# A change to a kernel

A Trainium2 kernel in raw Bass. Each change is traced through the code before it is run; then its result is given, and at the end why.

## The inputs

From the reference program:

~~~python
D_MODEL = 1024
BATCH = 1
SEQ = 1024
DEPTH = 1
DEC_BATCH = 8
DEC_SEQ = 1
PAST_LEN = 2048
PAGE_SIZE = 128
HEAD_DIM = 64
N_Q_HEADS = 8
N_KV_HEADS = 2
GQA_GROUP = N_Q_HEADS // N_KV_HEADS
ATTN_WIDTH = N_Q_HEADS * HEAD_DIM
KV_WIDTH = N_KV_HEADS * HEAD_DIM
WINDOW = 128
ROT_DIM = HEAD_DIM // 4
ROPE_THETA = 500000.0
N_REC_HEADS = 4
REC_DK = 128
REC_DV = 128
REC_WIDTH = N_REC_HEADS * REC_DK
REC_VWIDTH = N_REC_HEADS * REC_DV
REC_CHUNK = 64
MIX_WIDTH = ATTN_WIDTH + REC_VWIDTH
IN_SIZES = (ATTN_WIDTH, KV_WIDTH, KV_WIDTH, REC_WIDTH, REC_WIDTH, REC_VWIDTH, REC_VWIDTH)
IN_WIDTH = sum(IN_SIZES)
SPLIT_POINTS = tuple(int(s) for s in np.cumsum(IN_SIZES)[:-1])
D_FF = -(-8 * D_MODEL // (3 * 256)) * 256
EPS = 1e-6
kernel_name = 'hymba_swa_sink_hgrn2_decode_step'
F32 = jnp.float32
_drawn_inputs = setup_inputs
def setup_inputs(seed: int = 0) -> dict:
    key = jax.random.key(seed)
    ks = jax.random.split(key, 20)
    w_keep = min(WINDOW, PAST_LEN)
    nrm = jax.random.normal
    return {
        'x_prompt': nrm(ks[0], (BATCH, SEQ, D_MODEL), F32),
        'x_sample': nrm(ks[1], (DEC_BATCH, DEC_SEQ, D_MODEL), F32),
        'cache_k_win': nrm(ks[2], (DEPTH, DEC_BATCH, w_keep, N_KV_HEADS, HEAD_DIM), F32),
        'cache_v_win': nrm(ks[3], (DEPTH, DEC_BATCH, w_keep, N_KV_HEADS, HEAD_DIM), F32),
        'state_hgrn': 0.5 * nrm(ks[4], (DEPTH, DEC_BATCH, N_REC_HEADS, REC_DK, REC_DV), F32),
        'w_in': nrm(ks[5], (DEPTH, D_MODEL, IN_WIDTH), F32) * D_MODEL ** -0.5,
        'w_out': nrm(ks[6], (DEPTH, MIX_WIDTH, D_MODEL), F32) * MIX_WIDTH ** -0.5,
        'w_gate': nrm(ks[7], (DEPTH, D_MODEL, D_FF), F32) * D_MODEL ** -0.5,
        'w_up': nrm(ks[8], (DEPTH, D_MODEL, D_FF), F32) * D_MODEL ** -0.5,
        'w_down': nrm(ks[9], (DEPTH, D_FF, D_MODEL), F32) * D_FF ** -0.5,
        'norm_pre_mix': 1.0 + 0.02 * nrm(ks[10], (DEPTH, D_MODEL), F32),
        'norm_post_mix': 1.0 + 0.02 * nrm(ks[11], (DEPTH, D_MODEL), F32),
        'norm_pre_ffn': 1.0 + 0.02 * nrm(ks[12], (DEPTH, D_MODEL), F32),
        'norm_post_ffn': 1.0 + 0.02 * nrm(ks[13], (DEPTH, D_MODEL), F32),
        'attn_sinks': nrm(ks[14], (DEPTH, N_Q_HEADS), F32),
        'rec_lb': 0.5 * nrm(ks[15], (DEPTH + 1, REC_WIDTH), F32),
        'rec_out_norm': 1.0 + 0.02 * nrm(ks[16], (DEPTH, N_REC_HEADS, REC_DV), F32),
    }
def setup_inputs(seed=0):
    import zlib
    import numpy as np
    out = dict(_drawn_inputs(seed))
    spreads = {}
    factors = {'norm_post_mix': 3.39,
     'norm_pre_ffn': 3.478,
     'norm_post_ffn': 4.751,
     'attn_sinks': 3.609,
     'rec_out_norm': 3.352}
    for name, (base, spread) in spreads.items():
        noise = np.random.default_rng([zlib.crc32(name.encode()), seed]).standard_normal(out[name].shape)
        drawn = base * np.exp(spread * noise) if base else spread * noise
        out[name] = __import__('jax').numpy.asarray(drawn.astype(out[name].dtype))
    for name, factor in factors.items():
        out[name] = (out[name] * factor).astype(out[name].dtype)
    return out
~~~

## The kernel

This version passes the check below. Parts that the changes do not touch are left out, as marked.

~~~python
import math
import numpy as np
import concourse.bass as bass
from concourse import mybir
F32 = mybir.dt.float32
F32R = mybir.dt.float32r
U8 = mybir.dt.uint8
ALU = mybir.AluOpType
ACT = mybir.ActivationFunctionType
AX = mybir.AxisListType
P = 128
DM = 1024
SEQ, DECB = 1024, 8
ROWS = SEQ + DECB
KT = DM // P
HD, NQ, NKV = 64, 8, 2
GRP = NQ // NKV
WIN = 128
# ... lines 19 to 21 left out
CH = 3
# ... lines 23 to 32 left out
NEG = -1.0e30
# ... lines 34 to 45 left out
RG = 3
# ... lines 47 to 60 left out
HALF = ROWS // 2
OSLOTS = QUADS * NOUT
HALVES = FT // 2
EARLY = 8
NEED_MIX = (2, 4, 6, 6)
DR, DH = 4, 4
# ... lines 67 to 77 left out
COPY_AT = {v: n + 1 for n, v in enumerate(COPIED)}
# ... lines 79 to 81 left out
ADD_AT = {v: n + 1 for n, v in enumerate(ADDED)}
# ... lines 83 to 86 left out
PIX = {v: n for n, v in enumerate(PRODS)}
# ... lines 88 to 90 left out
JIX = {v: n for n, v in enumerate(JOBS)}
# ... lines 92 to 103 left out
    earlier = [v for v in JOBS[:n] if ring(v) == ring(job)]
# ... lines 105 to 113 left out
READ_AT = {v: n + 1 for n, v in enumerate(READS)}
PIECES = ("11", "22", "12", "21")
GATE_AT = {v: n + 1 for n, v in enumerate(v for v in READS if v[0] in PIECES and v[1] % 2 == 0)}
HIDDEN_AT = {v: n + 1 for n, v in enumerate(v for v in READS if v[0] in PIECES and v[1] % 2)}
# ... lines 118 to 136 left out
PRE_MIX, POST_MIX, PRE_FFN, POST_FFN = range(4)
def rows_of(i):
    return (P * i, P if i < NBLK else DECB)
def shape_constants():
    ident = np.eye(P, dtype=np.float32)
    half = ROT // 2
    q = WIN + np.arange(WIN)[:, None]
    k = np.arange(2 * WIN)[None, :]
    band = (k <= q) & (q - k < WIN)
    amask = np.where(band, 0.0, NEG).astype(np.float32)
# ... lines 147 to 152 left out
    cos, sin = np.ones((P, ROWS), np.float32), np.zeros((P, ROWS), np.float32)
    for b in range(0, P, HD):
        for d in range(ROT):
            cos[b + d], sin[b + d] = np.cos(ang[d % half]), np.sin(ang[d % half]) * (-1 if d < half else 1)
    return {"c_ident": ident, "c_amask": amask, "c_lmask": lmask, "c_cos": cos, "c_sin": sin}
def build(nc, t_in, t_out):
    base = (nc.sbuf_base + 31) // 32 * 32
    end = nc.sbuf_top // 32 * 32
    def at(name, shape, dt, offset):
        size = math.prod(shape[1:]) * (1 if dt == U8 else 4)
        assert offset + size <= end, (name, offset + size - end)
        return nc.alloc_sbuf_tensor_at(name, shape, dt, offset=offset), (offset + size + 31) // 32 * 32
    o = base
    act_hi, o = at("act_hi", [P, KT, ROWS], F32R, o)
    act_lo, o = at("act_lo", [P, KT, ROWS], F32R, o)
    at_mix = o
    mix, o = at("mix", [P, KT, ROWS], F32, o)
# ... lines 170 to 182 left out
    orow = small("orow", [P, 2, HD])
# ... lines 184 to 207 left out
    sinkc = small("sinkc", [DECB * NQ, 1])
    sst = small("sst", [P, 8])
    lmask, o = at("lmask", [P, LEVELS, P], U8, o)
# ... lines 211 to 217 stand in the diff
    r_q, o = at("r_q", [P, ROWS], F32, o)
    r_f, o = at("r_f", [P, ROWS], F32, o)
    at_th = o
    th, o = at("th", [P, 2, CW], F32, o)
    r0, o = at("r0", [P, ROWS], F32, o)
    at_att = o
    sm, o = at("sm", [P, 2, 2 * WIN], F32, o)
    prob, o = at("prob", [P, 2, 2 * WIN], F32, o)
    pt, o = at("pt", [P, 4, P], F32, o)
    amask, o = at("amask", [P, 2 * WIN], F32, o)
# ... lines 228 to 237 left out
    cos, oo = at("cos", [P, ROWS], F32, at_krow)
    sin, oo = at("sin", [P, ROWS], F32, oo)
    kwin, oo = at("kwin", [P, P], F32, at_krow - 2 * 4096)
    kn_s, _ = at("kn_s", [DECB, P], F32, oo)
    lmask32, oo = at("lmask32", [P, LEVELS, P], F32, at_krow - 4096 + 32)
    assert oo <= at_krow
    xr = [at(f"xr{i}", [P, DM], F32, offset)[0] for i, offset in enumerate((at_hq, at_hg, at_hg + 4096))]
# ... lines 245 to 251 stand in the diff
        return mix[:, k, cols(c)]
    vs, oo = at("vs", [P, DECB, P], F32, at_att)
    px, oo = at("px", [DECB * NQ, P], F32, oo)
# ... lines 255 to 260 left out
    ib, _ = at("ib", [P, DECB, P], F32, region + 8256)
# ... lines 262 to 267 left out
    s4_hi, _ = at("s4_hi", [P, 4, HALF], F32R, at_s4)
    mix_r, _ = at("mix_r", [P, KT, ROWS], F32R, at_mix)
# ... lines 270 to 280 left out
    e_buf, _ = at("e_buf", [P, HALF], F32, o)
# ... lines 282 to 285 left out
    f_buf, _ = at("f_buf", [P, 512], F32, at_sqs + piece_bytes)
    v1s = [at(f"v1_{i}", [P, HALF], F32, offset)[0] for i, offset in enumerate(v1_at)]
    rawx, _ = at("rawx", [P, 2, KT, P], F32, at_z1 + 4 * piece_bytes)
# ... lines 289 to 297 left out
    p_late, _ = at("p_late", [P, HALF], F32, v1_at[6])
    p_pq, _ = at("p_pq", [P, HALF], F32, at_pq)
    p_z2, _ = at("p_z2", [P, HALF], F32, at_z2)
# ... lines 301 to 310 left out
    a_ring, _ = at("a_ring", [P, DH, 2, HALF], F32R, region)
    b_ring = [(w_hi[:, (2 + n) % 4, 0:4].rearrange("p k n -> p (k n)"), w_lo[:, (2 + n) % 4, 0:4].rearrange("p k n -> p (k n)"))
              for n in range(DH)]
    act_hi32, _ = at("act_hi32", [P, KT, ROWS], F32, base)
    act_lo32, _ = at("act_lo32", [P, KT, ROWS], F32, base + 4 * KT * ROWS)
# ... lines 316 to 323 left out
    t_lo, _ = at("t_lo", [P, HALVES, 512], F32R, at_rawx + 2 * 4096)
# ... lines 325 to 330 left out
    def a_first(m):
        return (slice(None), m, slice(HALF, ROWS)) if m < 8 else (slice(None), m - 8, slice(0, HALF))
# ... lines 333 to 341 left out
    h_d = nc.dram_tensor("h_scratch", (FT, P, ROWS), F32).ap()
    hs_d = nc.dram_tensor("h_sums", (len(SUMS), HALVES, P, HALF), F32).ap()
    td_d = nc.dram_tensor("w_sums", (len(WSUMS), HALVES, P, 512), F32).ap()
    pair = [nc.alloc_psum_tensor(f"pair{i}", [P, 2, 512], F32) for i in range(4)]
    bank = [pair[i // 2][:, i % 2, :] for i in range(8)]
    J = [bank[0], bank[1]]
    BS, BP, BO, BR = bank[2], bank[3], bank[4], bank[5]
    BL = [bank[6], bank[7]]
    JB = [bank[n] for n in FIRST_BANKS]
    def unit_bank(u):
        return (JB[u] if u < len(JB) else J[u % 2])[:, 0:CW]
    def state(c):
        return states[:, c - 1, :]
    def x_rows(i):
# ... lines 356 to 358 left out
    def sem(name):
        if name not in sems:
            sems[name] = nc.alloc_semaphore(name)
        return sems[name]
    w_in = t_in["w_in"][0]
    w_out = t_in["w_out"][0]
    def cols(c):
        return slice(CW * c, CW * c + CW)
    def quad(j):
        return slice(QW * (QUADS - 1 - j), QW * (QUADS - j))
    def half_rows(ij):
        return slice(HALF, ROWS) if ij[0] == "1" else slice(0, HALF)
    def ffn_tile(m, ij):
        return m + HALVES * (ij[1] == "2")
    def stored(m, ij, sums=False):
# ... lines 374 to 378 left out
    def pieces_stored(engine):
        for m in (HALVES - 2, HALVES - 1):
            for ij in PIECES:
                engine.wait_ge(sem(f"h_out{m % 2}_{ij}"), stored(m, ij, True))
# ... lines 383 to 398 left out
    def weight_parts(n):
        dst = raw[:, n % 2]
        if n < NIN:
            kind, m = TILES[n]
            if kind == "q":
                return [(dst[:, :, HD * g:HD * g + HD],
                         w_in[:, CQ + HD * (m + GRP * g):CQ + HD * (m + GRP * g) + HD].rearrange("(k p) n -> p k n", p=P))
                        for g in range(NKV)]
# ... lines 407 to 409 left out
        part = [(dst[HD * g:HD * g + HD, 0:4, :],
                 w_out[HD * GRP * g:HD * GRP * (g + 1), c:c + P].rearrange("(t p) n -> p t n", p=HD)) for g in range(NKV)]
# ... lines 412 to 414 left out
    for n in range(N12):
        slot_total[n % 2] += 16 * len(weight_parts(n))
        raw_count.append(slot_total[n % 2])
# ... lines 418 to 424 left out
    def split_at(tick):
        out = [n for n, t in ((4, 19), (5, 21), (NIN, 118), (NIN + 1, 121), (NIN + 2, 124), (NIN + 3, 126), (NIN + 4, 128),
                              (NIN + 5, 130)) if t == tick]
        if tick % 6 == 1 and 6 <= tick // 6 + 2 < NIN:
            out.append(tick // 6 + 2)
# ... lines 430 to 437 left out
    def slot_tiles(slot):
        return [NIN + 6 + k for k, v in enumerate((1, 3)) if v == slot]
    def early_weights(slot):
        return [("X", q) for q, v in enumerate((28, 29)) if v == slot]
# ... lines 442 to 444 left out
    def attention_steps(tick):
        d = tick - AT0
        out = []
        if d % 2 == 0:
            for step, i in (("PT", d // 2 - 1), ("OT", d // 2 - 2), ("S", d // 2)):
                if 0 <= i < NITEM:
                    out.append((step, i))
        else:
            for step, i in (("PV", (d - 3) // 2), ("Q", (d + 1) // 2)):
                if 0 <= i < NITEM:
                    out.append((step, i))
        return out
    def recurrence_steps(tick):
        out = []
        for h in range(NREC):
            d = tick - (HG0 + HGS * h)
            if d in (-4, -1):
                out.append(("it" + "ab"[d == -1], h))
            if d == -1:
                out.append(("prep", h))
            if d == 0:
                out.append(("diag", h))
            if 1 <= d <= LEVELS:
                out.append(("level", h, d - 1))
            out += [(s, h) for s, v in (("kta", 9), ("ktb", 10), ("u", 11), ("o", 13), ("ot", 16)) if d == v]
        return out
    def gate_input(u):
        kind, m, c = unit_of(u)
        return {"rq": r_q, "rf": r_f, "rg": r_f if m else r_i}[kind][:, cols(c)]
    ROPE_UNITS = [u for u in range(UNITS) if unit_of(u)[0] in ROPE]
    def rot_steps(tick):
        out = []
        out += [("vt", n) for n, t in enumerate((17, 22, 24)) if t == tick]
        for c in range(CH):
            done = 2 * unit_index("k", 0, c) + 3
            out += [("k_high", c)] * (tick == done + 1) + [("k_low", c)] * (tick == done + 2)
        if tick == 26:
            out.append(("kw", 0))
        return out
    def sample_steps(tick):
        out = []
        d = tick - SA0
        out += [(s,) for s, v in (("ks_t", 0), ("s_score", 2), ("s_turn", 4), ("s_back", 6), ("s_out", 7)) if d == v]
# ... lines 488 to 525 left out
    for v, (p, m) in enumerate(STEPS):
        landed[a_slot(v)[1]] += 16
        a_count.append(landed[a_slot(v)[1]])
        landed[B_SEM[v % DR]] += 16 * {"M5": 2, "M6": 0}.get(p, 1)
        b_count.append(landed[B_SEM[v % DR]])
# ... lines 531 to 538 left out
    def block_rows(b):
        r = (HALF if b < 2 else 0) + QW * (b % 2)
        return slice(r, r + QW)
# ... lines 542 to 548 left out
    def _(sp):
# ... lines 550 to 554 left out
        def load_x(c, k0, k1):
            sp.dma_start(mix[:, k0:k1, cols(c)], chunk_major(c)[:, k0:k1, :]).then_inc(sem(f"x0_in{c}" if c else f"fw_in{k0 // 2}"), 16)
# ... lines 557 to 572 left out
        sp.wait_ge(sem("pool_set"), 2)
        for dst, src in ((cos, t_in["c_cos"]), (sin, t_in["c_sin"])):
            for b in range(0, P, HD):
# ... lines 576 to 580 left out
        for dst, src in ((amask[:], t_in["c_amask"]), (lmask32[:], t_in["c_lmask"]),
# ... lines 582 to 589 left out
        for tick in range(TICKS):
# ... lines 591 to 595 left out
            if tick == 30:
                sp.wait_ge(sem("v_rows"), 3)
                sp.dma_start(t_out["v_p"].rearrange("o b w n d -> (o b w) (n d)"), vrow[:, NBLK - 1, :]).then_inc(sem("stored"), 16)
                for new, out in ((kn_s[:, :], "k_s"), (vrow[0:DECB, NBLK, :], "v_s")):
                    sp.dma_start(t_out[out][0, :, WIN - 1].rearrange("b n d -> b (n d)"), new).then_inc(sem("stored"), 16)
            if tick == 34:
                for cache, out in (("cache_k_win", "k_s"), ("cache_v_win", "v_s")):
                    sp.dma_start(t_out[out][0, :, 0:WIN - 1].rearrange("b w n d -> b (w n d)"),
                                 t_in[cache][0, :, 1:WIN].rearrange("b w n d -> b (w n d)")).then_inc(sem("win_out"), 16)
# ... lines 605 to 672 left out
        def store_h(m, ij):
            sp.wait_ge(sem("hid"), HIDDEN_AT[ij, 2 * m + 1])
            sp.dma_start(h_d[ffn_tile(m, ij)][:, half_rows(ij)], piece(m, ij)).then_inc(sem(f"h_out{m % 2}_{ij}"), 16)
# ... lines 676 to 698 left out
        def load_a(v):
# ... lines 700 to 715 left out
            else:
# ... lines 717 to 720 left out
                else:
                    ij = {"M1": "22", "M2": "22", "M5": "12", "M6": "21", "M7": "11"}[p]
                    sp.wait_ge(sem(f"h_out{m % 2}_{ij}"), stored(m, ij, True))
# ... lines 724 to 754 left out
        def store_sums(m):
            order = ((("M6", "21"), ("M5", "12"), ("M1", "22"), ("M2", "e"), ("M7", "e")) if m < EARLY // 2 else
                     (("M1", "e"), ("M6", "21"), ("M5", "12"), ("M2", "22"), ("M7", "11")))
            for n, (p, ij) in enumerate(order):
# ... lines 759 to 762 left out
                else:
                    sp.dma_start(dst, piece(m, ij)).then_inc(sem(f"h_out{m % 2}_{ij}"), 16)
# ... lines 765 to 772 left out
        def store_quarters(m):
            for n, (p, x) in enumerate((("M1", f_buf[:]), ("M4", w_quarter[2]), ("M6", w_quarter[1]), ("M7", w_quarter[3]),
# ... lines 775 to 804 left out
                store_sums(HALVES - 1)
        sp.wait_ge(sem("y_out"), 16 * 12)
    @blk.gpsimd
# ... lines 808 to 817 stand in the diff
            for step in recurrence_steps(tick):
                if step[0] == "prep":
                    h = step[1]
# ... lines 821 to 829 left out
            for step in sample_steps(tick):
                if step[0] == "ks_t":
                    pool.wait_ge(sem("at_out"), NITEM)
                    pool.memset(qp[:], 0.0).then_inc(sem("pool_set"), 1)
# ... lines 834 to 890 left out
        for k in range(0, KT, 2):
            add_to_x2(1, k, slice(HALF, ROWS))
# ... lines 893 to 896 left out
    def _(act):
        def copy(out, in_):
            return act.activation(out, in_, ACT.Copy)
        def weight_hi(n):
# ... lines 901 to 911 left out
            copy(hi, raw[:, n % 2]).then_inc(sem("w_hi_done"), 1)
# ... lines 913 to 915 left out
        def first_high(c, ks):
            if c:
                act.wait_ge(sem(f"x0_in{c}"), 16)
            for k in ks:
                if c == 0 and k % 2 == 0:
                    act.wait_ge(sem(f"fw_in{k // 2}"), 16)
                act.activation(act_hi[:, k, cols(c)], x_tile(k, c), ACT.Copy, scale=gain[:, PRE_MIX, k:k + 1]).then_inc(sem("n_hi"), 1)
# ... lines 923 to 928 left out
        def row_spread(g):
            r = P * RG * g
            w = min(P * RG, ROWS - r)
            act.wait_ge(sem("r_bc"), g + 1)
            copy(r0[:, r:r + w], bank[7][:, 0:w]).then_inc(sem("r0_done"), 1)
# ... lines 934 to 960 left out
        def mix_high(i):
# ... lines 962 to 964 left out
            copy(act_hi[:, 0:4, cols(c)], mix[:, 0:4, cols(c)]).then_inc(sem("mix_hi"), 1)
            act.wait_ge(sem("th_read"), units_before(SILU, UNITS - CH + i + 1))
            if c == CH - 1:
                act.wait_ge(sem("mix_done"), 1)
            copy(act_hi[:, 4:8, cols(c)], mix[:, 4:8, cols(c)]).then_inc(sem("mix_hi"), 1)
        for tick in range(TICKS):
# ... lines 971 to 981 left out
            for n in split_at(tick):
                weight_hi(n)
            for step in rot_steps(tick):
# ... lines 985 to 996 stand in the diff
                    if n == 4:
                        copy(vrow[:, b0:b0 + 4, :], BR.rearrange("p (b d) -> p b d", b=4)).then_inc(sem("v_rows"), 1)
                    else:
                        copy(vrow[0:DECB, b0, :], BR[0:DECB, 0:P]).then_inc(sem("v_rows"), 1)
                if step[0] == "kw":
                    act.wait_ge(sem("kw_mm"), 1)
                    copy(kn_s[:, :], BR[0:DECB, P:2 * P])
                    copy(kc_s[:], kraw[:, SEQ:ROWS]).then_inc(sem("kc_saved"), 1)
                    copy(kwin[:], BR[:, 0:P]).then_inc(sem("kw_out"), 1)
            for step, i in attention_steps(tick):
                t, j, e = i // NBLK, i % NBLK, i % 2
                k0 = WIN if j == 0 else 0
                if step == "Q":
# ... lines 1010 to 1012 left out
                    copy(q_hi[:, e, :], mix[:, t, P * j:P * j + P]).then_inc(sem("q_high"), 1)
                elif step == "S":
                    act.wait_ge(sem("at_max"), i + 1)
                    if i:
                        act.wait_ge(sem("at_pt"), i)
                    for g in range(NKV):
                        act.activation(prob[:, g, k0:], sm[:, g, k0:], ACT.Exp, bias=negm[:, e, g:g + 1], scale=SCALE,
                                       accum_out=den[:, e, g:g + 1])
                    act.activation(esk[:, e, :], tsum[:, e, :], ACT.Exp).then_inc(sem("at_exp"), 1)
                elif step == "PT":
# ... lines 1023 to 1028 left out
                    copy(pv[:, :, kb:, :], bv[:, :, kb:, :]).then_inc(sem("at_ptc"), 1)
                elif step == "OT":
                    act.wait_ge(sem("at_ot"), i + 1)
                    copy(mix[:, t, P * j:P * j + P], BO[:, P:2 * P]).then_inc(sem("at_out"), 1)
            for step in recurrence_steps(tick):
                h = step[1]
                if step[0] in ("ita", "itb"):
                    a = step[0] == "itb"
                    act.wait_ge(sem("i_turned"), 2 * h + a + 1)
# ... lines 1038 to 1044 stand in the diff
                    act.wait_ge(sem("k_turned"), 2 * h + a + 1)
                    copy(krow[:, 4 * a:4 * a + 4, :], BR.rearrange("p (b d) -> p b d", b=4)).then_inc(sem("k_rows"), 1)
                if step[0] == "o":
                    act.wait_ge(sem("o_mm"), h + 1)
                    for c in range(NBLK):
                        ins = act.activation(ast[:, c, :], BL[c // 4][:, P * (c % 4):P * (c % 4) + P], ACT.Square,
                                             accum_out=oss[:, c:c + 1])
                    ins.then_inc(sem("o_ss"), 1)
                    root(ostd[:], oss[:], 1.0 / (4 * RD), "o_ss", h + 1).then_inc(sem("o_std"), 1)
            for step in sample_steps(tick):
                if step[0] == "ks_t":
                    act.wait_ge(sem("win_k"), 16)
                    act.wait_ge(sem("kc_saved"), 1)
                    copy(kst[:, :, 0], kc_s[:]).then_inc(sem("ks_cols"), 1)
                if step[0] == "s_score":
                    act.wait_ge(sem("s_mm"), 1)
                    copy(stx[:], BO[:, 0:DECB * NQ]).then_inc(sem("s_act"), 1)
# ... lines 1062 to 1066 left out
                if step[0] == "s_back":
                    act.wait_ge(sem("s_mm"), 3)
                    copy(ptx[:], BP[:, 0:DECB * NQ]).then_inc(sem("s_act"), 1)
# ... lines 1070 to 1074 left out
            if tick % 2:
                unit_read(tick // 2)
                if tick // 2 >= UNITS - CH:
                    mix_high(tick // 2 - (UNITS - CH))
        def down_hi(v):
            if v < FULL:
                act.wait_ge(sem(B_SEM[v % DR]), b_count[v])
                act.wait_ge(*b_free(v))
                copy(b_ring[v % DH][0], b_in[v % DR]).then_inc(sem("d_hi_done"), 1)
            if v in TURN_AT:
                t = TURN_AT[v]
                act.wait_ge(sem(B_SEM[(AT["M5"] + t) % DR]), b_count[AT["M5"] + t])
                copy(t_hi(t), t_in32[:, t])
# ... lines 1088 to 1090 left out
            copy(a_tile(v, 0), slot).then_inc(sem("h_hi_done"), 1)
        def y_copy(p):
            dst = {"M3": "12", "M1": "11", "M4": "21"}.get(p)
            for mt in range(4):
                act.wait_ge(sem("acc_mm"), 4 * DOWN.index(p) + mt + 1)
                out = y_tile(dst, mt) if dst else y_tmp[:, mt]
                copy(two(out), dpair(mt)[:, :, 0:QW]).then_inc(sem("y_cp"), 1)
# ... lines 1098 to 1110 left out
        def job_high(job):
# ... lines 1112 to 1126 left out
            copy(w_hi[:, (2 + ring(job)) % 4, 0:k], src).then_inc(sem("wf_hi"), 1)
# ... lines 1128 to 1140 left out
        def h2_high(j, h):
# ... lines 1142 to 1144 left out
            copy(act_hi[:, 4 * h:4 * h + 4, quad(j)], mix[:, 4 * h:4 * h + 4, quad(j)]).then_inc(sem("h2_hi"), 1)
        def sum_high(which):
            for i in range(2):
# ... lines 1148 to 1153 left out
                copy(dst, src).then_inc(sem("s_high"), 1)
# ... lines 1155 to 1180 left out
        def copy_v1(n, q):
# ... lines 1182 to 1189 left out
            copy(two(v1(q)), pair[psum_pair(n)][:, :, 0:QW]).then_inc(sem("v1_copy"), 1)
# ... lines 1191 to 1258 left out
    def _(pe):
        def products(out, weights, c, lo, hi, first=False):
            for k in range(lo, hi):
                if first:
                    pe.wait_ge(sem("n_lo"), KT * c + k + 1)
                for s, (a, b) in enumerate(((weights[0], act_hi), (weights[0], act_lo), (weights[1], act_hi))):
                    mm = pe.matmul(out, a[:, k, :], b[:, k, cols(c)], start=(k == 0 and s == 0), stop=(k == KT - 1 and s == 2))
            return mm
        def keep_warm(n):
            for _ in range(n):
                pe.matmul(BR[:, 0:P], ones[:], ones[:], start=True, stop=True)
        br_free = None
        def take_br(sem_name, value):
            nonlocal br_free
            if br_free is not None:
                pe.wait_ge(sem(br_free[0]), br_free[1])
            br_free = (sem_name, value)
# ... lines 1276 to 1291 left out
        for tick in range(TICKS):
# ... lines 1293 to 1302 left out
            mm = products(unit_bank(u), w_tiles(n), c, 4 * half, 4 * half + 4, u < LEAD * CH and u % LEAD == 0)
            if half:
                mm.then_inc(sem("unit"), 1)
            for step in rot_steps(tick):
                if step[0] == "vt":
                    b0, nb = V_GROUPS[step[1]]
                    pe.wait_ge(sem("unit_act"), unit_index("v", 0, 1 if step[1] == 0 else 2) + 2)
                    take_br("v_rows", step[1] + 1)
                    for b in range(nb):
                        r, w = rows_of(b0 + b)
                        mm = pe.transpose(BR[0:w, P * b:P * b + P], vt[:, r:r + w], ident[:])
                    mm.then_inc(sem("v_turned"), 1)
                if step[0] == "kw":
                    pe.wait_ge(sem("rope"), ROPE_UNITS.index(unit_index("k", 0, 2)) + 1)
                    take_br("kw_out", 1)
                    for (r, w), c in ((rows_of(NBLK - 1), 0), (rows_of(NBLK), P)):
                        mm = pe.transpose(BR[0:w, c:c + P], kraw[:, r:r + w], ident[:])
                    mm.then_inc(sem("kw_mm"), 1)
            for step, i in attention_steps(tick):
                t, j, e = i // NBLK, i % NBLK, i % 2
                kbs = (1,) if j == 0 else (0, 1)
                if step == "S":
                    pe.wait_ge(sem("k_low"), (P * (j + 1) - 1) // CW + 1)
                    pe.wait_ge(sem("q_low"), i + 1)
                    if i:
                        pe.wait_ge(sem("at_max"), i)
# ... lines 1329 to 1335 stand in the diff
                    if i:
                        pe.wait_ge(sem("at_ptc"), i)
                    for g in range(NKV):
# ... lines 1339 to 1341 left out
                elif step == "PV":
# ... lines 1343 to 1346 left out
                    for g in range(NKV):
                        for kb in kbs:
                            mm = pe.matmul(BO[:, HD * g:HD * g + HD], pt[:, 2 * g + kb, :], vrow[:, j - 1 + kb, HD * g:HD * g + HD],
# ... lines 1350 to 1354 left out
            for step in recurrence_steps(tick):
                h = step[1]
                if step[0] in ("ita", "itb"):
# ... lines 1358 to 1360 left out
                    take_br("i_rows", 2 * h + a + 1)
                    for b in range(4):
                        c = 4 * a + b
                        mm = pe.transpose(BR[:, P * b:P * b + P], r_i[:, P * c:P * c + P], ident[:])
# ... lines 1365 to 1386 left out
                if step[0] in ("kta", "ktb"):
                    a = step[0] == "ktb"
                    pe.wait_ge(sem("hq_step"), LEVELS * (h + 1))
                    take_br("k_rows", 2 * h + a + 1)
                    for b in range(4):
                        c = 4 * a + b
                        mm = pe.transpose(BR[:, P * b:P * b + P], hk[:, P * c:P * c + P], ident[:])
# ... lines 1394 to 1409 left out
                if step[0] == "ot":
# ... lines 1411 to 1462 left out
        def out_products(slot, lo, hi):
            w = w_tiles(NIN + slot % NOUT)
            for k in range(lo, hi):
                for s, (a, b) in enumerate(((w[0], act_hi), (w[0], act_lo), (w[1], act_hi))):
# ... lines 1467 to 1531 left out
        def down(v, mt, s):
            p, m = STEPS[v]
            cut = slice(P * mt, P * mt + P)
# ... lines 1535 to 1538 left out
            for n, (b, a) in enumerate(((bh, ah), (bh, al), (bl, ah))):
# ... lines 1540 to 1589 left out
    def _(dve):
        chain = [0]
        def then(ins):
            chain[0] += 1
            ins.then_inc(sem("dve_chain"), 1)
# ... lines 1595 to 1597 left out
        def weight_lo(n):
            hi, lo = w_tiles(n)
            dve.wait_ge(sem("w_hi_done"), n + 1)
            dve.tensor_tensor(lo, raw[:, n % 2], hi.bitcast(F32), ALU.subtract).then_inc(sem("w_split"), 1)
        def first_low(c, ks):
            for k in ks:
                dve.wait_ge(sem("n_hi"), KT * c + k + 1)
                dve.scalar_tensor_tensor(out=act_lo[:, k, cols(c)], in0=x_tile(k, c), scalar=gain[:, PRE_MIX, k:k + 1],
                                         in1=act_hi[:, k, cols(c)].bitcast(F32), op0=ALU.mult, op1=ALU.subtract).then_inc(sem("n_lo"), 1)
        def row_diag(g):
# ... lines 1608 to 1613 left out
            for i in range(RG):
                ins = dve.tensor_scalar(diag[:, i, :], ident[:], rstd[:, RG * g + i:RG * g + i + 1], None, ALU.mult)
            ins.then_inc(sem("r_diag"), 1)
        def row_angles(g):
            r = slice(P * RG * g, min(P * RG * (g + 1), ROWS))
# ... lines 1619 to 1634 left out
        def lower_bound():
            dve.wait_ge(sem("const_in"), NCONST)
            then(dve.tensor_tensor(lbt[:, 4, :], lbl[:, 0, :], lbl[:, 1, :], ALU.max))
            dve.tensor_tensor(lbt[:, 0, :], lbl[:, 0, :], lbt[:, 4, :], ALU.subtract)
            dve.tensor_tensor(lbt[:, 1, :], lbl[:, 1, :], lbt[:, 4, :], ALU.subtract).then_inc(sem("lb_in"), 1)
# ... lines 1640 to 1647 left out
        def rope(u):
            kind, m, c = unit_of(u)
            r = ROPE_UNITS.index(u)
            x = kraw[:, cols(c)] if kind == "k" else mix[:, m, cols(c)]
# ... lines 1652 to 1654 left out
            dve.tensor_tensor(x, unit_bank(u), cos[:, cols(c)], ALU.mult)
            dve.stream_shuffle(tmp, unit_bank(u), ROT_MASK).then_inc(sem("unit_act"), 1)
            dve.wait_ge(sem("unit_act"), u + 1)
            then(dve.tensor_tensor(tmp, tmp, sin[:, cols(c)], ALU.mult))
# ... lines 1659 to 1669 stand in the diff
            dve.wait_ge(sem("unit"), u + 1)
            if kind in ROPE:
                rope(u)
# ... lines 1673 to 1691 left out
            dst = {"v": vt, "ri": r_i}[kind][:, cols(c)] if kind in ("v", "ri") else gate_input(u)
            dve.tensor_tensor(dst, unit_bank(u), r0[:, cols(c)], ALU.mult).then_inc(sem("unit_act"), 1)
            if kind == "ri" and c == CH - 1:
                dve.wait_ge(sem("unit_act"), u + 1)
                dve.tensor_copy(i_s[:, m, :], r_i[:, SEQ:ROWS]).then_inc(sem("s_saved"), 1)
        def unit_finish(u):
# ... lines 1698 to 1703 left out
            if kind == "rf":
                dve.tensor_scalar(z, th[:, s % 2, :], f_scale[:, m:m + 1], f_shift[:, m:m + 1], ALU.mult, ALU.add).then_inc(sem("th_read"), 1)
                if c == CH - 1:
                    dve.wait_ge(sem("th_read"), s + 1)
                    dve.tensor_copy(f_s[:, m, :], r_f[:, SEQ:ROWS]).then_inc(sem("f_done"), 1)
                    dve.tensor_scalar(k_s[:, m, :], r_f[:, SEQ:ROWS], -1.0, 1.0, ALU.mult, ALU.add).then_inc(sem("ks_saved"), 1)
            elif kind == "rq":
                dve.scalar_tensor_tensor(out=z, in0=th[:, s % 2, :], scalar=1.0, in1=z, op0=ALU.add, op1=ALU.mult)\
                    .then_inc(sem("th_read"), 1)
                if c == CH - 1:
                    dve.wait_ge(sem("th_read"), s + 1)
                    then(dve.tensor_copy(q_s[:, m, :], r_q[:, SEQ:ROWS]))
            else:
                w = CW if c < CH - 1 else CW - DECB
# ... lines 1718 to 1720 left out
                if c == CH - 1:
# ... lines 1722 to 1735 left out
        def mix_low(i):
            c = BACK[i]
            for kk in range(2):
                dve.wait_ge(sem("mix_hi"), 2 * i + kk + 1)
                dve.tensor_tensor(act_lo[:, 4 * kk:4 * kk + 4, cols(c)], mix[:, 4 * kk:4 * kk + 4, cols(c)],
                                  act_hi[:, 4 * kk:4 * kk + 4, cols(c)].bitcast(F32), ALU.subtract).then_inc(sem("mix_lo"), 1)
        for tick in range(TICKS):
# ... lines 1743 to 1753 left out
            for step in rot_steps(tick):
                if step[0] == "k_low":
                    keys_low(step[1])
            for step, i in attention_steps(tick):
                t, j, e = i // NBLK, i % NBLK, i % 2
                k0 = WIN if j == 0 else 0
                if step == "Q":
                    dve.wait_ge(sem("q_high"), i + 1)
                    dve.tensor_tensor(q_lo[:, e, :], mix[:, t, P * j:P * j + P], q_hi[:, e, :].bitcast(F32), ALU.subtract)\
                        .then_inc(sem("q_low"), 1)
                elif step == "S":
                    dve.wait_ge(sem("at_s"), i + 1)
                    if i:
                        dve.wait_ge(sem("at_exp"), i)
                    for g in range(NKV):
                        ins = dve.tensor_tensor_reduce(sm[:, g, k0:], BS[:, 2 * WIN * g + k0:2 * WIN * (g + 1)], amask[:, k0:],
                                                       1.0, -3.0e38, ALU.add, ALU.max, mx[:, e, g:g + 1])
                    then(ins)
                    then(dve.scalar_tensor_tensor(out=negm[:, e, :], in0=mx[:, e, :], scalar=-SCALE, in1=nsink[:, t:t + GRP + 1:GRP],
                                                  op0=ALU.mult, op1=ALU.min))
                    dve.tensor_tensor(tsum[:, e, :], sink[:, t:t + GRP + 1:GRP], negm[:, e, :], ALU.add).then_inc(sem("at_max"), 1)
                elif step == "PT":
# ... lines 1776 to 1778 left out
                elif step == "PV":
# ... lines 1780 to 1782 left out
                    dve.tensor_tensor(orow[:], BO[:, 0:P].rearrange("p (g d) -> p g d", g=2),
                                      bc(rden[:, e, :].unsqueeze(2), [P, 2, HD]), ALU.mult).then_inc(sem("at_or"), 1)
            if tick % 2 == 0 and 0 < tick // 2 <= UNITS - CH:
                unit_finish(tick // 2 - 1)
            for step in recurrence_steps(tick):
# ... lines 1788 to 1794 left out
                if step[0] == "diag":
# ... lines 1796 to 1800 left out
                    for a in range(2):
                        ins = dve.tensor_tensor(ast[:, 4 * a:4 * a + 4, :], BL[a].rearrange("p (b t) -> p b t", b=4),
                                                bc(ident[:].unsqueeze(1), [P, 4, P]), ALU.mult)
                    ins.then_inc(sem("diag_read"), 1)
                    dve.wait_ge(sem("diag_read"), h + 1)
                if step[0] == "level":
# ... lines 1807 to 1813 stand in the diff
                    mv = lmask[:, n, :].rearrange("p (b e s) -> p b e s", e=2, s=hs)[:, :, 1, :]
                    k = P - hs
                    dve.copy_predicated(av[0:k, :, :, 1, :], bc(mv[0:k].unsqueeze(1), [k, NBLK, nb, hs]),
                                        BL[n % 2][0:k, :].rearrange("p (c b s) -> p c b s", c=NBLK, s=hs)).then_inc(sem("level_read"), 1)
                    dve.wait_ge(sem("level_read"), LEVELS * h + n + 1)
                if step[0] == "u":
# ... lines 1820 to 1824 left out
                    for c in range(NBLK):
                        u_c = BL[c // 4][:, P * (c % 4):P * (c % 4) + P]
                        if c == 0:
                            ins = dve.tensor_copy(state(1), u_c)
                        else:
                            ins = dve.scalar_tensor_tensor(out=state(c + 1), in0=state(c), scalar=gl[:, c:c + 1],
                                                           in1=u_c, op0=ALU.mult, op1=ALU.add)
                        ins.then_inc(sem("chain"), 1)
                        dve.wait_ge(sem("chain"), NBLK * h + c + 1)
                if step[0] == "o":
# ... lines 1835 to 1837 left out
                    for a in range(2):
                        ins = dve.tensor_tensor(orn[:, 4 * P * a:4 * P * a + 4 * P].rearrange("p (b t) -> p b t", b=4),
                                                BL[a].rearrange("p (b t) -> p b t", b=4),
                                                bc(orstd[:, 4 * a:4 * a + 4].unsqueeze(2), [P, 4, P]), ALU.mult)
                    ins.then_inc(sem("o_norm"), 1)
                if step[0] == "ot":
                    for a in range(2):
                        dve.wait_ge(sem("o_turned"), 2 * h + a + 1)
                        dve.tensor_scalar(mix[:, 4 + h, 4 * P * a:4 * P * a + 4 * P], BL[a], rnorm[:, h:h + 1], None, ALU.mult)\
                            .then_inc(sem("o_cols"), 1)
# ... lines 1848 to 1854 stand in the diff
                                              mix[HD * g:HD * g + HD, 0:GRP, SEQ:ROWS])
                    ins.then_inc(sem("qp_done"), 1)
                if step[0] == "s_turn":
# ... lines 1858 to 1866 left out
                if step[0] == "s_out":
                    dve.wait_ge(sem("s_mm"), 4)
                    for g in range(NKV):
                        ov = BO[HD * g:HD * g + HD, 0:n].rearrange("p (b t) -> p t b", t=NQ)
                        ins = dve.tensor_copy(mix[HD * g:HD * g + HD, 0:GRP, SEQ:ROWS], ov[:, GRP * g:GRP * g + GRP, :])
                    ins.then_inc(sem("s_vec"), 1)
                if step[0] == "r_outer":
# ... lines 1874 to 1877 left out
                    for b in range(DECB):
                        ins = dve.scalar_tensor_tensor(out=st[:, b, :], in0=ib[:, b, :], scalar=k_s[:, h, b:b + 1], in1=st[:, b, :],
                                                       op0=ALU.mult, op1=ALU.add)
                    ins.then_inc(sem("s_state"), 1)
# ... lines 1882 to 1897 left out
            if tick % 2:
                unit_read(tick // 2)
                i = tick // 2 - (UNITS - CH)
                if i >= 0:
                    unit_finish(tick // 2)
                if i >= 0 and BACK[i] == CH - 1:
                    dve.tensor_tensor(mix[:, 4:8, SEQ:ROWS], o_s[:], g_s[:], ALU.mult).then_inc(sem("mix_done"), 1)
                if i >= 0:
                    mix_low(i)
        def job_low(job):
# ... lines 1908 to 1913 left out
            dve.tensor_tensor(w_lo[:, r, 0:k], src, w_hi[:, r, 0:k].bitcast(F32), ALU.subtract).then_inc(sem("wf_split"), 1)
        def weight_sums(name, q):
            a = raw_a(q)
            ra, rb = raws[a], raws[a + 1]
            if name == "T":
                dve.wait_ge(sem(f"fw_in{a}"), raw_loads(q, a))
                dve.wait_ge(sem(f"fw_in{a + 1}"), raw_loads(q, a + 1))
                then(dve.tensor_tensor(t12[:, 4:8], rb[:, 0:4], ra[:, 0:4], ALU.subtract))
                dve.tensor_tensor(t12[:, 0:4], rb[:, 4:8], t12[:, 4:8], ALU.subtract).then_inc(sem("wf_t"), 1)
            elif name == "T3":
                dve.tensor_tensor(rb[:, 0:4], rb[:, 4:8], rb[:, 0:4], ALU.subtract).then_inc(sem("wf_t"), 1)
            elif name == "T4":
                dve.wait_ge(sem("wf_t"), 3 * q + 2)
                dve.tensor_tensor(ra[:, 0:4], ra[:, 4:8], t12[:, 0:4], ALU.subtract).then_inc(sem("wf_t"), 1)
# ... lines 1928 to 1941 left out
        def new_h(j, h):
# ... lines 1943 to 1946 left out
            for k in range(4 * h, 4 * h + 4):
                x = mix[:, k, quad(j)]
                ins = dve.scalar_tensor_tensor(out=x, in0=x, scalar=gain[:, PRE_FFN, k:k + 1], in1=qinv[:], op0=ALU.mult, op1=ALU.mult)
            ins.then_inc(sem("h2_f"), 1)
        def h2_low(j, h):
            if j >= 2 and h == 0:
                return
            ks = slice(4 * h, 4 * h + 4)
            dve.wait_ge(sem("h2_hi"), 2 * j + h + 1 if j < 2 else 4 + j - 1)
            dve.tensor_tensor(act_lo[:, ks, quad(j)], mix[:, ks, quad(j)], act_hi[:, ks, quad(j)].bitcast(F32), ALU.subtract)\
                .then_inc(sem("h2_lo"), 1)
        def sum_rows(which, i):
# ... lines 1959 to 1961 left out
            dst, x, y, op = {1: (a22, a21, a22, ALU.add), 3: (a21, a11, a21, ALU.subtract),
                             2: (a11, a22, a11, ALU.subtract), 4: (a12, a12, a11, ALU.subtract)}[which]
# ... lines 1964 to 1971 left out
        def sum_low(which):
            for i in range(2):
                r = QW * (1 - i)
                rows, first = slice(r, r + QW), slice(HALF + r, HALF + r + QW)
# ... lines 1976 to 1980 left out
                dve.tensor_tensor(lo, src, hi.bitcast(F32), ALU.subtract).then_inc(sem("s_low"), 1)
# ... lines 1982 to 2010 left out
        def ffn_read(n, ij, q):
# ... lines 2012 to 2031 left out
            else:
                out = piece(m, ij)
                if m >= 2:
                    dve.wait_ge(sem(f"h_out{m % 2}_{ij}"), stored(m - 2, ij, ij != "11" or m - 2 >= EARLY // 2))
# ... lines 2036 to 2221 left out
~~~

## The check

Each version is built for the chip and then run in the instruction-level simulator with its race detector on. The run must end, and the outputs must be finite and agree with the reference within bounds. A version can fail by a data race, a semaphore race, a deadlock, NaN or inf, wrong values, a read of memory that it has not written, or a refusal by the build. The simulator fills memory that was never written with NaN and refuses most reads of bytes that still belong to an earlier tile.

## Change 1, to the kernel above

~~~diff
--- before.py
+++ after.py
@@ -211,7 +211,8 @@
     assert o - small_from <= 4096, o - small_from
     region = small_from + 4096
     o = region
-    k_hi, o = at("k_hi", [P, NKV, ROWS], F32R, o)
+    k_hi, _ = at("k_hi", [P, ROWS], F32R, o)
+    k_lo, o = at("k_lo", [P, ROWS], F32R, o + 4 * ROWS)
     vrow, o = at("vrow", [P, RT, P], F32, o)
     r_i, o = at("r_i", [P, ROWS], F32, o)
     at_rq = o
@@ -245,7 +246,6 @@
     diag, oo = at("diag", [P, RG, P], F32, at_th)
     kraw = r_f
     vt = r_q
-    k_lo, _ = at("k_lo", [P, NKV, ROWS], F32R, at_mix + 6 * 4 * ROWS)
     q_hi, oo = at("q_hi", [P, 2, P], F32R, at_mix + 5 * 4 * ROWS)
     q_lo, _ = at("q_lo", [P, 2, P], F32R, oo)
     def x_tile(k, c):
@@ -808,10 +808,6 @@
     def _(pool):
         pool.memset(cos[:], 1.0).then_inc(sem("pool_set"), 1)
         pool.memset(sin[:], 0.0).then_inc(sem("pool_set"), 1)
-        pool.memset(k_hi[:].bitcast(F32), 0.0).then_inc(sem("pool_set"), 1)
-        for c in range(CH):
-            pool.wait_ge(sem("n_lo"), KT * (c + 1))
-            pool.memset(k_lo[:, :, cols(c)].bitcast(F32), 0.0).then_inc(sem("pool_set"), 1)
         pool.wait_ge(sem("const_in"), NCONST)
         pool.tensor_copy(lmask[:], lmask32[:]).then_inc(sem("pool_set"), 1)
         for tick in range(TICKS):
@@ -985,12 +981,7 @@
                 if step[0] == "k_high":
                     c = step[1]
                     act.wait_ge(sem("rope"), ROPE_UNITS.index(unit_index("k", 0, c)) + 1)
-                    if c == 0:
-                        act.wait_ge(sem("pool_set"), 3)
-                    for g in range(NKV):
-                        h = slice(HD * g, HD * g + HD)
-                        ins = copy(k_hi[h, g, cols(c)], kraw[h, cols(c)])
-                    ins.then_inc(sem("k_high"), 1)
+                    copy(k_hi[:, cols(c)], kraw[:, cols(c)]).then_inc(sem("k_high"), 1)
                 if step[0] == "vt":
                     act.wait_ge(sem("v_turned"), step[1] + 1)
                     b0, n = V_GROUPS[step[1]]
@@ -1038,7 +1029,7 @@
                     if h and not a:
                         act.wait_ge(sem("o_mm"), h)
                     if h == 0 and not a:
-                        act.wait_ge(sem("pool_set"), 4 + CH)
+                        act.wait_ge(sem("pool_set"), 3)
                     copy(irow[:, 4 * a:4 * a + 4, :], BR.rearrange("p (b d) -> p b d", b=4)).then_inc(sem("i_rows"), 1)
                 if step[0] in ("kta", "ktb"):
                     a = step[0] == "ktb"
@@ -1329,7 +1320,9 @@
                     out = BS.rearrange("p (g k) -> p g k", g=2)
                     k0 = WIN if j == 0 else 0
                     for n, (a, b) in enumerate(((q_hi, k_hi), (q_hi, k_lo), (q_lo, k_hi))):
-                        mm = pe.matmul(out[:, :, k0:], a[:, e, :], b[:, :, P * (j - 1) + k0:P * (j + 1)], start=(n == 0), stop=(n == 2))
+                        for g in range(NKV):
+                            mm = pe.matmul(out[:, g, k0:], a[HD * g:HD * g + HD, e, :], b[HD * g:HD * g + HD, P * (j - 1) + k0:P * (j + 1)],
+                                           start=(n == 0), stop=(n == 2))
                     mm.then_inc(sem("at_s"), 1)
                 elif step == "PT":
                     pe.wait_ge(sem("at_exp"), i + 1)
@@ -1659,11 +1652,7 @@
             dve.tensor_tensor(x, x, tmp, ALU.add).then_inc(sem("rope"), 1)
         def keys_low(c):
             dve.wait_ge(sem("k_high"), c + 1)
-            dve.wait_ge(sem("pool_set"), 4 + c)
-            for g in range(NKV):
-                h = slice(HD * g, HD * g + HD)
-                ins = dve.tensor_tensor(k_lo[h, g, cols(c)], kraw[h, cols(c)], k_hi[h, g, cols(c)].bitcast(F32), ALU.subtract)
-            ins.then_inc(sem("k_low"), 1)
+            dve.tensor_tensor(k_lo[:, cols(c)], kraw[:, cols(c)], k_hi[:, cols(c)].bitcast(F32), ALU.subtract).then_inc(sem("k_low"), 1)
         sm_rope = hk
         def unit_read(u):
             kind, m, c = unit_of(u)
@@ -1807,7 +1796,7 @@
                     n = step[2]
                     dve.wait_ge(sem("level_mm"), LEVELS * h + n + 1)
                     if n == 0 and h == 0:
-                        dve.wait_ge(sem("pool_set"), 4 + CH)
+                        dve.wait_ge(sem("pool_set"), 3)
                     decay(h, n)
                     nb, hs = P // (2 << n), 1 << n
                     av = ast[:].rearrange("p c (b e s) -> p c b e s", e=2, s=hs)
@@ -1848,7 +1837,7 @@
             for step in sample_steps(tick):
                 n = DECB * NQ
                 if step[0] == "ks_t":
-                    dve.wait_ge(sem("pool_set"), 5 + CH)
+                    dve.wait_ge(sem("pool_set"), 4)
                     dve.wait_ge(sem("at_out"), NITEM)
                     for g in range(NKV):
                         ins = dve.tensor_copy(qp[HD * g:HD * g + HD, :, GRP * g:GRP * g + GRP].rearrange("p b t -> p t b"),
~~~

### Trace

1. The hunks in order.
 - Allocation: `k_hi` shrinks from [P, 2, ROWS] to [P, ROWS] at `region`. `k_lo` becomes [P, ROWS] at `o + 4 * ROWS`.
 - The old `k_lo` in mix planes 6 and 7 goes.
 - Pool: the memset of `k_hi` and three memsets of `k_lo` go, with four increments of `pool_set` and three waits on `n_lo`.
 - ACT `k_high`: one full-partition copy, with no wait on `pool_set`.
 - ACT `ita`: wait 4 + CH becomes 3.
 - PE step "S": three matmuls over 128 rows become six over 64 rows, into bank `BS`.
 - DVE `keys_low`: one subtract, with no wait on `pool_set`.
 - DVE level: wait 4 + CH becomes 3.
 - DVE `ks_t`: wait 5 + CH becomes 4.

2. Allocation in bytes. ROWS = 1032, so a row of one plane is 4128 bytes, which is 32 × 129. `k_hi` covers region to region + 4128, and `k_lo` covers region + 4128 to region + 8256. The old `k_hi` was 2 × 4128 = 8256 bytes. The cursor ends at the same place, so `vrow`, `r_i` and all later offsets stay put. `ib` at `region + 8256` still begins just past both. The new `k_lo` occupies the bytes of the old second plane of `k_hi`, which step "S" also read until its last trip. Its lifetime therefore fits inside the old one.

3. Does anything still depend on the zeros? The old tensors had plane g nonzero only on partitions 64g to 64g+63, so a contraction over 128 rows selected one KV head. The new operands are `a[HD * g:HD * g + HD, e, :]` and `b[HD * g:HD * g + HD, ...]`, rows 0:64 and 64:128. The slice does the selection itself. Every partition of `k_hi` is written by `copy(k_hi[:, cols(c)], kraw[:, cols(c)])`, and every partition of `k_lo` by the single subtract. No unwritten byte is read: for item i, PE waits `k_low` at `(P * (j + 1) - 1) // CW + 1`. With CW = ROWS/3 = 344, j = 0 gives 1, j = 3 gives 511 // 344 + 1 = 2, and j = 7 gives 1023 // 344 + 1 = 3. The highest columns read are 896 to 1023, inside the three chunks.

4. Count `pool_set`. Before: cos 1, sin 2, `k_hi` 3, `k_lo` 4 to 6, lmask 7, `qp` 8. Now: cos 1, sin 2, lmask 3, `qp` 4. The lmask waits were 4 + 3 = 7 and are now 3; the `qp` wait was 5 + 3 = 8 and is now 4. SP waits for 2 before loading cos and sin, and both memsets are still the first two. The numbers agree.

5. Does dropping the `n_lo` waits on Pool free something too early? They guarded x in mix planes 6 and 7 against the `k_lo` memsets. Those memsets are gone. The next Pool instruction, `pool.tensor_copy(lmask[:], lmask32[:])`, sits behind `const_in`, NCONST, and writes `lmask`'s own slot. It closes on that wait.

6. ACT and DVE ordering. `k_high` waits for `rope` of the k unit of chunk c, then writes and increments once. `keys_low` waits `k_high` at c + 1, subtracts, and increments `k_low` once. The sources `kraw` and `k_hi` start at partition 0, so the quadrants match. PE waits on `k_low`, which implies `k_high`. Increments per chunk remain one each.

7. Operand legality of the matmuls. Stationary: 64 rows by 128 columns of `q_hi[:, e, :]`. Moving: 64 rows by 256 columns, or 128 when j = 0. Both sit at partition 0 or both at 64, allowed row-tile starts. Output: `out[:, g, k0:]`, 128 partitions, with 256 fp32 columns at most. Shapes fit one bank.

8. Now the order and flags, for a middle item, j = 3, k0 = 0. `out = BS.rearrange("p (g k) -> p g k", g=2)` puts g = 0 in columns 0 to 255 and g = 1 in columns 256 to 511. `BS` is `bank[2]`, one 2 KiB bank. The issue sequence is:
 - n = 0, g = 0: start=True, columns 0 to 255 receive q_hi·k_hi.
 - n = 0, g = 1: start=True, columns 256 to 511 receive q_hi·k_hi.
 - n = 1, g = 0: start=False, q_hi·k_lo.
 - n = 1, g = 1: start=False.
 - n = 2, g = 0 and g = 1: start=False, stop=True, q_lo·k_hi.

 Does the second start spare the first group? The Trainium skill's PSUM page says a first matmul clears the written bits over the whole 2 KiB bank times the quadrants it writes, whichever bytes it writes. Both outputs cover all four quadrants. So the second matmul clears the bits of columns 0 to 255; the data stay there. The third matmul, without start, finds clear bits and overwrites: q_hi·k_hi of head group 0 is lost. The sixth leaves g = 1 correct, as nothing cleared its bits after its own start. The old code had one matmul per n covering both g, hence a single start.

9. The effect by hand. Columns 0 to 255 end as q_hi·k_lo + q_lo·k_hi, the rounding residues only. For g = 0 the scores are nearly zero, finite, then `amask` is added and softmax runs. At j = 0 the columns are 128 to 255 and 384 to 511, the same bank, with the same loss. At i = NITEM - 1 the same again. So prompt query heads 0 to 3 attend almost uniformly in their windows instead of by score. `negm` still bounds the exponent, `den` is positive, so no NaN arises. The attention rows feed `mix` and the output projection, so half of the attention heads are wrong by order one.

10. A second matter in the same lines: g = 0 uses array rows 0 to 63 and g = 1 rows 64 to 127, different row tiles writing one bank and the same quadrants. The tensor engine page states that such matmuls overlap, and the PSUM page that two row tiles may not write one bank at once, a collision on the chip. No semaphore stands between the six. Whether the race detector models this inside one engine queue is not settled by the printed lines. With the usual queue order taken for PE, it passes unnoticed; otherwise it would be reported as a bank conflict.

11. Remaining places. `mm.then_inc(sem("at_s"), 1)` sits on the last matmul only. The tensor engine page has matmuls complete in program order, so one increment per item covers all six, and DVE waits `i + 1`. The guards `at_max` before writing `BS` are unchanged. No cyclic wait was added.

12. Weighing. The layout, the `pool_set` counts and the key split hold. The lost q_hi·k_hi product of group 0 occurs on every item and every schedule, caused by two open groups in one bank each with its own start. The row-tile conflict is real for the chip but depends on whether it is detected. The forecast is finite wrong values, with a bank conflict as the lesser alternative.

Verdict before the run: it gives wrong values (chance of passing: 4 in 100).

### Result

The version failed with a data race.

~~~text
PsumBankConflict: PSUM bank conflict (core 0): PE WRITE(pair1) and the earlier PE WRITE(pair1) both use PSUM bank 2, partitions 0-31, and nothing orders them: the earlier instruction is PE instruction #241 and engine PE is only synchronized with PE instructions through #204. PSUM collision: two Tensor Engine matmuls from different row tiles (stationary operands at SBUF partitions 0 and 64, tiling mode 64x128) write the same PSUM bank quadrant (partitions 0-127 and 0-127) without ordering. The PE array runs different row tiles of one tiling mode concurrently; on trn2 this is NRT error 1004 (PSUM_COLLISION) at 4 or more fp32 columns per matmul and silently wrong sums at 1-2 columns.
Prior Instruction I-3961 :  PE Matmult wait:S[q_low]>=1 out=[dt.float32@pair1_set+128:[[1024, 128], [1, 128]]] in=[dt.float32r@k_hi_86_set:[[1032, 64], [1, 128]], dt.float32r@q_hi_114_set:[[256, 64], [1, 128]]] start_tensor_calc=True stop_tensor_calc=False tile_size=(64, 128) tile_position=(0, 0) 
Current Instruction I-3962 :  PE Matmult out=[dt.float32@pair1_set+384:[[1024, 128], [1, 128]]] in=[dt.float32r@k_hi_86_set+66048:[[1032, 64], [1, 128]], dt.float32r@q_hi_114_set+16384:[[256, 64], [1, 128]]] start_tensor_calc=True stop_tensor_calc=False tile_size=(64, 128) tile_position=(64, 0) 
~~~

## Trying a fix

Step 10 found it: I-3961 (g = 0, row tile 0) and I-3962 (g = 1, row tile 64) write PSUM bank 2, `BS`, unordered. Step 8's second start also erases group 0's bits. Finishing group 0 and waiting for it cures both; no spare bank is printed.

~~~diff
--- before.py
+++ after.py
@@ -1320,6 +1320,9 @@
                     out = BS.rearrange("p (g k) -> p g k", g=2)
                     k0 = WIN if j == 0 else 0
-                    for n, (a, b) in enumerate(((q_hi, k_hi), (q_hi, k_lo), (q_lo, k_hi))):
-                        for g in range(NKV):
+                    for g in range(NKV):
+                        if g:
+                            mm.then_inc(sem("at_s_first"), 1)
+                            pe.wait_ge(sem("at_s_first"), i + 1)
+                        for n, (a, b) in enumerate(((q_hi, k_hi), (q_hi, k_lo), (q_lo, k_hi))):
                             mm = pe.matmul(out[:, g, k0:], a[HD * g:HD * g + HD, e, :], b[HD * g:HD * g + HD, P * (j - 1) + k0:P * (j + 1)],
                                            start=(n == 0), stop=(n == 2))
~~~

Group 0's three products end before group 1 starts, so the later start clears only bits that nobody needs. The wait at i + 1 counts one increment per item, and item i + 1 is ordered behind group 1 through `at_s` and `at_max`. `at_s` keeps its count. The new risks are one more semaphore, whose total is not printed, and an ordering in left-out lines that leaned on the removed Pool waits. Both look small. Chance of passing: 86 in 100.

The patched version passed the check.

The pass confirms the wait between the groups, though the patched version was not run on a chip. It cures the fault: `pe.wait_ge(sem("at_s_first"), i + 1)` orders the two row tiles, and group 0 is complete before the second start. No run tested the wait and the new loop order apart. The patch gives up the overlap of the two row tiles; putting g = 1 in a different bank from `BS` would keep it, but the printed lines show no bank that is free for it. The rest of the change stays.

## Why change 1 failed

The deciding rule comes from the Trainium skill's PSUM page and the message alike: different row tiles of one tiling mode run concurrently and may not write the same PSUM bank and quadrants without ordering, even in disjoint columns. The old matmul contracted over all 128 rows, using the zeros to select the head group, so there was no second row tile. A chip would be harmed: the page gives error 1004 for at least 4 fp32 columns, and these have 128.

The trace in hindsight. Step 10 found the real cause but left it open: "Whether the race detector models this inside one engine queue is not settled", and "With the usual queue order taken for PE, it passes unnoticed". Queue order was allowed as possible protection for two row tiles, although the step had just cited the rule that it does not give any. Step 12 then ranked the pair as "the lesser alternative". The slices `HD * g` with g = 0 and 1, the single bank `BS` and the absence of any wait between the matmuls showed an unordered pair on every item.

Even by the trace's own account the pair comes first: it is complete at the second matmul, while the overwrite of step 8 needs the third. That second fault, `start=(n == 0)` for both groups open in one bank, follows from the PSUM page, but no run showed it by itself. The patched version lacks it, since group 0 ends before group 1 starts.

Step 3 names only the upper block of the last read: at j = 7 the columns are 768 to 1023, still within the chunks covered by the wait.

To carry over. When one full-height matmul is split into partition slices that fall in different row tiles of one tiling mode, as at 0 and 64 here, check that no two of these row tiles write the same quadrant of one PSUM bank, or that a semaphore wait or an explicit drain separates them. PE queue order does not separate them, and disjoint columns of the same bank and quadrant do not help.
